# A change to a kernel

A Trainium2 kernel in Tile for eight cores. Each change is traced through the code before it is run; then its result is given, and at the end why.

## The inputs

From the reference program:

~~~python
D_MODEL = 1024
BATCH = 1
SEQ = 2048
DEPTH = 1
GRID_W = 64
CTX_LEN = 256
D_MIX = D_MODEL
D_CONF = D_MIX // 4
D_SC = D_MIX // 4
GLA_HEADS = 4
GLA_DK = D_MIX // 4 // GLA_HEADS
GLA_DV = D_MIX // 2 // GLA_HEADS
GLA_RANK = 16
GLA_TAU = 16.0
GLA_CHUNK = 32
CONF_K = 31
SC_K = 3
N_EXPERTS = 16
EC_FACTOR = 2
D_EXPERT = D_MODEL
EPS = 1e-6
CONF_IN = 2 * D_CONF
GLA_QK = GLA_HEADS * GLA_DK
GLA_V = GLA_HEADS * GLA_DV
SC_IN = 3 * D_SC
OFF_Q = CONF_IN
OFF_K = OFF_Q + GLA_QK
OFF_V = OFF_K + GLA_QK
OFF_AF = OFF_V + GLA_V
OFF_AB = OFF_AF + GLA_RANK
OFF_R = OFF_AB + GLA_RANK
OFF_SC = OFF_R + GLA_V
D_IN = OFF_SC + SC_IN
SPLITS = [OFF_Q, OFF_K, OFF_V, OFF_AF, OFF_AB, OFF_R, OFF_SC]
kernel_name = 'hybrid_conformer_gla_shortconv_ec_moe_dit'
~~~

The reference program's inputs, by name, type and shape, before any split over the cores:

~~~text
x: bfloat16 [1, 2048, 1024]
c: bfloat16 [1, 1024]
ctx: bfloat16 [1, 256, 1024]
c_ctx: bfloat16 [1024]
ada_w: bfloat16 [1, 1024, 6144]
ada_b: bfloat16 [1, 6144]
norm1_w: bfloat16 [1, 1024]
norm2_w: bfloat16 [1, 1024]
w_in: bfloat16 [1, 1024, 2848]
conf_dw_w: bfloat16 [1, 31, 256]
conf_dw_b: bfloat16 [1, 256]
conf_ln_w: bfloat16 [1, 256]
conf_ln_b: bfloat16 [1, 256]
gla_wa_f: bfloat16 [1, 16, 256]
gla_ba_f: bfloat16 [1, 256]
gla_wa_b: bfloat16 [1, 16, 256]
gla_ba_b: bfloat16 [1, 256]
gla_gn_w: bfloat16 [1, 512]
sc_w: bfloat16 [1, 3, 256]
sc_b: bfloat16 [1, 256]
w_out: bfloat16 [1, 1024, 1024]
router_w: bfloat16 [1, 1024, 16]
exp_w1: bfloat16 [1, 16, 1024, 1024]
exp_w3: bfloat16 [1, 16, 1024, 1024]
exp_w2: bfloat16 [1, 16, 1024, 1024]
final_norm_w: bfloat16 [1024]
~~~

## The kernel

This version passes the check below. Parts that the changes do not touch are left out, as marked.

~~~python
import numpy as np
import ml_dtypes
import concourse.bass as bass
from concourse import mybir
from concourse.libnrt import PhysicalAddress, get_dma_mask_from_physical, logical_to_physical_core_id
BF = mybir.dt.bfloat16
F16 = mybir.dt.float16
F32 = mybir.dt.float32
I32 = mybir.dt.int32
U32 = mybir.dt.uint32
A = mybir.AluOpType
AF = mybir.ActivationFunctionType
AX = mybir.AxisListType
P = 128
D = 1024
KT = 8
SEQ = 2048
TOK = 256
CAP = 256
WIN = 64
EPS = 1e-6
GROUPS = [list(range(8))]
O_Q, O_K, O_V, O_AF, O_R, O_SC, D_IN = 512, 768, 1024, 1536, 1568, 2080, 2848
def input_shard_spec():
    ax = ("core_a", "core_b", "hbm")
    return {
        "ada_w": (None, None, ax),
        "exp_w1": (None, ax, None, None),
        "exp_w3": (None, ax, None, None),
        "exp_w2": (None, ax, None, None),
    }
def _pid_table():
    rows = np.zeros((8, 170), np.float32)
    for r in range(8):
# ... lines 35 to 55 left out
    return rows
def _mask34():
    m = np.zeros((8, 96), np.float32)
    for r in range(8):
        f, b = float(r < 4), float(r >= 4)
        m[r, 0:16] = f
        m[r, 16:32] = b
        m[r, 32] = f
        m[r, 33] = b
        m[r, 64:96] = m[r, 0:32]
    return m
def kernel(tc, ins, outs):
    nc = tc.nc
    V, S, G, T, SY = nc.vector, nc.scalar, nc.gpsimd, nc.tensor, nc.sync
# ... lines 70 to 72 left out
    eye = np.eye(P, dtype=np.float32)
# ... lines 74 to 77 left out
    cb = np.concatenate([eye, wd, trl, blk, np.tile(np.arange(256)[None, :], (P, 1))], 1).astype(bf)
# ... lines 79 to 103 left out
    modr = nc.dram_tensor("modr", [8, P], F32)
    h2_all = nc.dram_tensor("h2_all", [SEQ, D], F16)
    ysend = [nc.dram_tensor("ysend%d" % e, [8 * WIN, D if e == 0 else D // 2], BF) for e in range(3)]
    def allgather(dst, src, pattern, local=False):
        with tc.collective(replica_groups=GROUPS, shared_outs=[dst], sems=1) as cc:
            (rv,) = cc.sems
            inc = cc.remote_dma_broadcast_einops(dst, src, remote_sem=rv, repeat=pattern)
            cc.wait_inc(rv, inc, acquire=[dst])
    def alltoall(dst, src, pattern):
        with tc.collective(replica_groups=GROUPS, shared_outs=[dst], sems=1) as cc:
            (rv,) = cc.sems
            inc = cc.remote_dma_broadcast_einops(dst, src, remote_sem=rv, rearrange=pattern)
            cc.wait_inc(rv, inc, acquire=[dst])
    with tc.sbuf_pool(name="const", bufs=1) as cp, tc.sbuf_pool(name="big", bufs=1) as wp, \
            tc.sbuf_pool(name="keep", bufs=1) as kp:
        cbt = cp.tile([P, 4 * P + 256], BF, name="cbt")
        ident = cbt[:, 0:P]
# ... lines 121 to 123 left out
        iota = cbt[:, 4 * P:4 * P + 256]
        par = cp.tile([P, P], BF, name="par")
        par2 = cp.tile([P, P], BF, name="par2")
        pidt = cp.tile([P, 170], F32, name="pidt")
        ltm = cp.tile([P, 2 * P], I32, name="ltm")
        cft = cp.tile([P, 8], F32, name="cft")
        selt = cp.tile([6, P + 2], BF, name="selt")
        tvt = cp.tile([P, 16, 3], BF, name="tvt")
        d0t = cp.tile([P, 64], F32, name="d0t")
        ones2 = cp.tile([P, 256], BF, name="ones2")
        ones = ones2[:, 0:P]
        onef = cp.tile([P, P], F32, name="onef")
        eps = cp.tile([P, 1], F32, name="eps")
        one1 = cp.tile([P, 1], F32, name="one1")
        epso = cp.tile([P, 1], F32, name="epso")
        zrow = cp.tile([P, D], BF, name="zrow")
        dum = cp.tile([P, 1], F32, name="dum")
        M5b = kp.tile([P, D], F32, name="M5b")
        FNb = kp.tile([P, D], BF, name="FNb")
        rw = kp.tile([P, KT, 16], BF, name="rw")
        with tc.sbuf_pool(name="mix", bufs=1) as mp, tc.psum_pool(name="ps1", bufs=1) as pp:
            def ps():
                return pp.tile([P, 512], F32, name="mm", tag="mm", bufs=4)
            def pstr(dt=F16):
                return pp.tile([P, 1024], dt, name="tr", tag="tr", bufs=2)
            tc_ms = tc.manual_schedule(engines={mybir.EngineType.PE, mybir.EngineType.Activation, mybir.EngineType.DVE, mybir.EngineType.SP, mybir.EngineType.Pool})
            tc_ms.__enter__()
            adat = wp.tile([P, KT, 768], BF, name="adat", offset=49152)
            xt = mp.tile([P, 2, D], BF, name="xt", tag="t_sc")
            xh = mp.tile([2, D], BF, name="xh", tag="t_xh")
            cx = mp.tile([P, 2, D], BF, name="cx", tag="t_cx")
            xsrc = ins["x"][0]
            winA = wp.tile([P, KT, 1056], BF, name="winA", offset=0)
# ... lines 157 to 178 left out
            wap = mp.tile([96, 4, P], BF, name="wap")
            wac = mp.tile([96, 64], BF, name="wac")
            wac2 = mp.tile([96, 2, 64], BF, name="wac2")
            m34 = mp.tile([96, 1], F32, name="m34")
            aT = mp.tile([96, 512], F16, name="aT")
            Pp = mp.tile([P, 5, 257], F32, name="Pp")
# ... lines 185 to 199 left out
            parT = cp.tile([P, P], F32, name="parT")
            idf16 = cp.tile([P, P], F16, name="idf16")
            idf32 = cp.tile([P, P], F32, name="idf32")
            ss = mp.tile([P, 5], F32, name="ss")
# ... lines 204 to 207 left out
            sT = mp.tile([P, 16], F32, name="sT")
            S.activation(out=sT[:], in_=parT[:, 0:16], func=AF.Silu)
            S.preload_act_table_set("natural_log_exp_and_others")
            shl = mp.tile([P, 4, 8], BF, name="shl")
# ... lines 212 to 222 left out
            msb = mp.tile([P, 6, 2], F32, name="msb")
            mtmp = mp.tile([P, 6, 2], F32, name="mtmp")
# ... lines 225 to 227 left out
            mall = cp.tile([P, 8, 6, 2], F32, name="mall")
            allgather(mall[:], msb[:], "R p q c -> S p R q c")
            winC = wp.tile([P, KT, 512], BF, name="winC", offset=16896)
            winR = wp.tile([P, KT, 512], BF, name="winR", offset=25088)
            winS = wp.tile([P, KT, 768], BF, name="winS", offset=33280)
            wck = mp.tile([P, KT, 2, 64], BF, name="wck", tag="t_wck")
            wcv = mp.tile([P, KT, P], BF, name="wcv", tag="t_wcv")
# ... lines 235 to 258 left out
            xT = kp.tile([P, KT, 258], BF, name="xT", tag="xT")
            rs = mp.tile([P, 5], F32, name="rs")
            junk = wp.tile([P, D], BF, name="junk", offset=71680)
            junk2 = wp.tile([P, D], BF, name="junk2", offset=73728)
# ... lines 263 to 266 left out
            S.activation(out=rs[:, 0:3], in_=rs[:, 0:3], func=AF.Exp, scale=-0.5)
            def xtrans(k2):
                t = pstr(BF)
                for u in range(2):
                    k = 2 * k2 + u
                    for i in range(2):
                        T.transpose(t[:, u * 258 + i * P:u * 258 + (i + 1) * P], xt[:, i, k * P:(k + 1) * P], ident)
                    T.transpose(t[:, u * 258 + 256:u * 258 + 258], xh[0:2, k * P:(k + 1) * P], ident[0:2, 0:2])
                o_ = xT[:, 2 * k2:2 * k2 + 2, :].rearrange("p a n -> p (a n)")
                if k2 < 2:
                    S.activation(out=o_, in_=t[:, 0:516], func=AF.Copy)
                else:
                    V.tensor_copy(o_, t[:, 0:516])
# ... lines 280 to 287 left out
            dgr = wp.tile([P, 2, 3, P], BF, name="dgr", offset=65536 + 4096)
# ... lines 289 to 292 left out
            rsb = mp.tile([P, 1024], F32, name="rsb", tag="tB")
# ... lines 294 to 301 left out
            ssc = mp.tile([P, 2], F32, name="ssc")
            S.activation(out=junk[:], in_=cx[:, 0, :], func=AF.Square, accum_out=ssc[:, 0:1])
            xrt = mp.tile([P, KT * 258], F32, name="xr", tag="tX")
            xr = xrt[:].rearrange("p (k n) -> p k n", k=KT)
            def xrm(E, k2):
                E.tensor_tensor(out=xr[:, 2 * k2:2 * k2 + 2, :], in0=xT[:, 2 * k2:2 * k2 + 2, :], in1=rsb[:, 0:258].unsqueeze(1).to_broadcast([P, 2, 258]), op=A.mult)
            xrm(G, 1)
            xrm(V, 0)
            mod = cp.tile([P, 48, 2], F32, name="mod")
            V.tensor_tensor(out=mod[:], in0=mall[:].rearrange("p r q c -> p (r q) c"),
                            in1=parT[:, 32:80].unsqueeze(2).to_broadcast([P, 48, 2]), op=A.add)
            g1 = cp.tile([P, 8, 2], F32, name="g1")
            V.scalar_tensor_tensor(out=g1[:], in0=mod[:, 8:16, :], scalar=1.0,
                                   in1=parT[:, 16:24].unsqueeze(2).to_broadcast([P, 8, 2]), op0=A.add, op1=A.mult)
            xrm(G, 3)
            xrm(V, 2)
            cxn = wp.tile([P, 2, D], F16, name="cxn", offset=65536)
# ... lines 319 to 321 left out
            hT = mp.tile([P, 2, KT, 258], F16, name="hT")
            hcT = mp.tile([P, KT, 256], F16, name="hcT", tag="t_hc")
            hxt = mp.tile([P, 1024], F32, name="hxt", tag="tC")
# ... lines 325 to 333 left out
            for i in range(2):
                G.tensor_scalar(out=cxn[:, i, :], in0=cx[:, i, :], scalar1=ssc[:, i:i + 1], scalar2=None, op0=A.mult)
            def proj(o_, w_, cols, n=256):
                for k in range(2 * KT):
                    T.matmul(o_, lhsT=w_[:, k // 2, cols], rhs=hT[:, k % 2, k // 2, 0:n], start=(k == 0), stop=(k == 2 * KT - 1))
# ... lines 339 to 345 left out
            lea = wp.tile([P, 5, 256], F32, name="lea", offset=57088)
            pz4 = pp.tile([P, 4, 256], F32, name="pz4", tag="oT", bufs=1)
            for dp in range(4):
                T.matmul(pz4[:, dp, :], lhsT=wap[:, dp, :], rhs=aT[:, 0:256], start=True, stop=True)
            qf = mp.tile([P, 2, 256], F32, name="qf")
            kf = mp.tile([P, 2, 256], F32, name="kf")
            qk16 = mp.tile([P, 2, 2, 256], F16, name="qk16")
            q16, k16 = qk16[:, 0, :, :], qk16[:, 1, :, :]
            def qkout(pr, pq_, pk_):
                S.activation(out=qf[:, pr, :], in_=pq_, func=AF.Copy, scale=0.125 / 64)
                S.activation(out=kf[:, pr, :], in_=pk_, func=AF.Copy)
                V.tensor_copy(qk16[:, 0, pr, :], qf[:, pr, :])
                V.tensor_copy(qk16[:, 1, pr, :], kf[:, pr, :])
# ... lines 359 to 363 left out
            for k4 in range(2):
# ... lines 365 to 368 left out
                ctt.append(t)
            def scan(dp, zsrc):
                V.scalar_tensor_tensor(out=lea[:, dp, :], in0=zsrc, scalar=0.0, in1=lea[:, dp, :], op0=A.min, op1=A.subtract)
                lr = lea[:, dp, ::-1] if dp in (2, 3) else lea[:, dp, :]
                V.tensor_tensor_scan(out=Pp[:, dp, 1:257], data0=ones2[:], data1=lr, initial=0.0, op0=A.mult, op1=A.add)
# ... lines 374 to 376 left out
            dT = mp.tile([P, 4, 256], F32, name="dT", tag="tA")
            V.tensor_tensor(out=dT[:], in0=Pm, in1=Pp[:, 0:4, 256:257].to_broadcast([P, 4, 256]), op=A.subtract)
            for k in range(KT):
                S.activation(out=hcT[:, k, :], in_=ctt[k // 4][:, (k % 4) * 256:(k % 4 + 1) * 256], func=AF.Identity, scale=g1[:, k, 1:2], bias=mod[:, k, 1:2])
            pq1 = ps()
            proj(pq1[:, 0:256], winA, slice(P, 2 * P))
            proj(pq1[:, 256:512], winA, slice(256 + P, 256 + 2 * P))
            vt = mp.tile([P, 2, 512], F16, name="vt")
            pvs = []
            def vproj(tt):
                pv = ps()
                for k in range(2 * KT):
                    T.matmul(pv[:], lhsT=hT[:, k % 2, k // 2, tt * P:(tt + 1) * P], rhs=winA[:, k // 2, O_V - O_Q:O_V - O_Q + 512], start=(k == 0), stop=(k == 2 * KT - 1))
                pvs.append(pv)
# ... lines 391 to 395 left out
            par2T = cp.tile([P, 80], F32, name="par2T")
# ... lines 397 to 399 left out
            cdg = [wp.tile([P, 31, P], BF, name="cdg%d" % ct, offset=(86016, 49152)[ct]) for ct in range(2)]
            cwt = mp.tile([P, 2, 31], F32, name="cwt")
            G.memset(zrow[:], 0.0)
            zp = mp.tile([P, 2, 4, 94], F16, name="zp")
# ... lines 404 to 408 left out
            gsb = mp.tile([P, 4], F32, name="gsb")
            V.tensor_copy(gsb[:], Pp[:, 0:4, 256])
            gall = mp.tile([P, 8, 4], F32, name="gall")
# ... lines 412 to 423 left out
            Pm = Pp[:, 0:4, 1:257]
            def dmul(out_f, k_f, e_f, out_b, k_b, e_b):
                V.tensor_tensor(out=out_f, in0=k_f, in1=e_f, op=A.mult)
                V.tensor_tensor(out=out_b, in0=k_b, in1=e_b, op=A.mult)
            kk = mp.tile([P, 4, 640], F16, name="kk")
            ek = wp.tile([P, 4, 640], F16, name="ek", offset=65536)
            eo = wp.tile([P, 4, 448], F16, name="eo", offset=65536 + 5120)
            S.activation(out=ek[:, :, 384:640], in_=dT[:], func=AF.Exp, scale=-1.0 / 16)
            ec1 = wp.tile([P, 256], F32, name="ec1", offset=62208)
# ... lines 433 to 435 left out
            ec2 = wp.tile([P, 256], F32, name="ec2", offset=63232)
# ... lines 437 to 447 left out
            kcT = mp.tile([P, 256], F16, name="kcT")
            V.tensor_tensor(out=kcT[:], in0=pk[:, 0:256], in1=ec2[:], op=A.mult)
            vc = mp.tile([P, 2, P], F16, name="vc")
            V.tensor_copy(vc[:], pv[:, 0:256].rearrange("p (t v) -> p t v", t=2))
            kt_tok = wp.tile([P, 2, 5, P], F16, name="kt_tok", offset=45568)
# ... lines 453 to 458 left out
            usb = mp.tile([P, 5, P], F16, name="usb", tag="t_xh")
            uall = wp.tile([P, 8, 5, P], F16, name="uall", offset=75776)
# ... lines 461 to 473 left out
            allgather(uall[:], usb[:], "R p d v -> S p R d v")
            def conf(ct):
                pc = ps()
                proj(pc[:, 256:512], winC, slice(256 + ct * P, 256 + (ct + 1) * P))
                proj(pc[:, 0:256], winC, slice(ct * P, (ct + 1) * P))
                return pc
            pcs = [conf(0), conf(1)]
            dkt = mp.tile([P, KT * 258], F32, name="dk", tag="tX")
# ... lines 482 to 487 left out
            dq = mp.tile([P, 4, 256], F32, name="dq", tag="tB")
            V.tensor_tensor(out=dq[:, :, 0:192].rearrange("p a (i n) -> p a i n", i=3), in0=Pm[:, :, 64:256].rearrange("p a (i n) -> p a i n", i=3),
                            in1=Pp[:, 0:4, 64:256:64].unsqueeze(3).to_broadcast([P, 4, 3, 64]), op=A.subtract)
            dd = mp.tile([P, 4, 256], F32, name="dd", tag="tC")
# ... lines 492 to 495 left out
            edq = wp.tile([P, 4, 256], F32, name="edq", offset=93952)
            edk = mp.tile([P, 4, 256], F32, name="edk", tag="tA")
# ... lines 498 to 500 left out
            cw = mp.tile([P, 4, 9, 8], F32, name="cw")
# ... lines 502 to 505 left out
            cl = mp.tile([P, 4, 9], F32, name="cl")
# ... lines 507 to 511 left out
            for ct in range(2):
                sg_ = wp.tile([P, 256], F32, name="sg_%d" % ct, offset=64256)
# ... lines 514 to 516 left out
            mixT = mp.tile([P, KT, 256], F16, name="mixT", tag="t_hc")
            def shortconv(ct):
# ... lines 519 to 521 left out
                cg = wp.tile([P, 258], F32, name="cg%d" % ct, offset=45568)
                S.activation(out=cg[:], in_=pg[:, 0:258], func=AF.Copy)
                zs = wp.tile([P, 258], F32, name="zs%d" % ct, offset=46656)
# ... lines 525 to 528 left out
                acc = wp.tile([P, 256], F32, name="acc%d" % ct, offset=47744)
# ... lines 530 to 534 left out
            qo = wp.tile([P, 4, 2, 256], F16, name="qo", offset=8192)
            qd = wp.tile([P, 4, 2, 256], F32, name="qd", offset=0)
            kd = wp.tile([P, 4, 256], F32, name="kd", offset=12288)
            qst = mp.tile([P, 4, 256], F16, name="qst")
# ... lines 539 to 553 left out
            dg = wp.tile([P, 36, P], F16, name="dg", offset=65536)
            G.tensor_tensor(out=dg[:], in0=ident.unsqueeze(1).to_broadcast([P, 36, P]),
                            in1=cl[:].rearrange("p a b -> p (a b)").unsqueeze(2).to_broadcast([P, 36, P]), op=A.mult)
            pcv = pp.tile([P, 512], F32, name="pcv", tag="tr", bufs=2)
# ... lines 558 to 561 left out
            zc = mp.tile([P, 2, 256], F32, name="zc", tag="t_wck")
            zcb = wp.tile([P, 2, 256], F16, name="zcb", offset=23872)
# ... lines 564 to 566 left out
            oT = pp.tile([P, 4, 256], F32, name="oT", tag="oT", bufs=1)
            sc = mp.tile([P, 2, 2, 2, 256], F16, name="sc", tag="t_sc")
            def scores(pr):
                so = [ps(), ps()]
                sd = pp.tile([P, 512], F32, name="sd", tag="tr", bufs=2)
# ... lines 572 to 609 left out
            wo = wp.tile([P, KT, D], BF, name="wo", offset=49152)
            SY.dma_start(out=wo[:], in_=ins["w_out"][0].rearrange("(k p) n -> p k n", p=P))
            ew = {}
            def expert_load(e, i, off, after=None):
                nm = ("exp_w1", "exp_w3", "exp_w2")[i]
                t = wp.tile([P, KT, D], BF, name="%s_%d" % (nm, e), offset=off)
                if after is not None:
                    G.tensor_copy(t[0:1, 0, 0:1], after)
                SY.dma_start(out=t[:], in_=ins[nm][0, e].rearrange("(k p) n -> p k n", p=P))
                ew[e, i] = t
            for e in range(3):
                w_ = D if e == 0 else D // 2
                SY.dma_start(out=ysend[e][:, :].rearrange("(b p) d -> p b d", p=P),
                             in_=zrow[:, 0:w_].unsqueeze(1).to_broadcast([P, 4, w_]))
# ... lines 624 to 629 left out
            zsq = mp.tile([P, 2, 256], BF, name="zsq")
            S.activation(out=zsq[:], in_=zc[:], func=AF.Square)
            uctx = mp.tile([P, 4, P], F16, name="uctx", tag="t_uc")
# ... lines 633 to 641 left out
            sin = mp.tile([P, 2, 4, P], F16, name="sin")
# ... lines 643 to 646 left out
            rg = mp.tile([P, 4, 256], F16, name="rg", tag="t_wcv")
            def rproj(rr):
                pr_ = ps()
                for i in range(2):
                    proj(pr_[:, i * 256:(i + 1) * 256], winR, slice((2 * rr + i) * P, (2 * rr + i + 1) * P))
                return pr_
            prs = [rproj(0)]
            S.preload_act_table_set("natural_log_exp_and_others")
            osq = mp.tile([P, 4, 256], F16, name="osq", tag="t_xh")
# ... lines 656 to 665 left out
            rso5 = mp.tile([P, 5, 256], F32, name="rso5")
# ... lines 667 to 677 left out
            m5s = mp.tile([8, P], F32, name="m5s")
# ... lines 679 to 697 left out
            for rr in range(2):
                hs2 = slice(2 * rr, 2 * rr + 2)
                S.activation(out=rg[:, hs2, :].rearrange("p a n -> p (a n)"), in_=prs[rr][:], func=AF.Silu)
                V.tensor_tensor(out=mixT[:, 2 + 2 * rr:4 + 2 * rr, :], in0=rg[:, hs2, :], in1=rso[:, hs2, :], op=A.mult)
            S.preload_act_table_set("natural_log_exp_and_others")
            x1t = kp.tile([P, KT, 256], F32, name="x1T")
            xsq = mp.tile([P, KT, 256], BF, name="xsq", tag="t_sc")
            g2 = cp.tile([P, 8], F32, name="g2")
            V.scalar_tensor_tensor(out=g2[:], in0=mod[:, 32:40, 0], scalar=1.0, in1=parT[:, 24:32], op0=A.add, op1=A.mult)
            x1g = mp.tile([P, KT * 258], F32, name="x1g", tag="tX")
            pys = [ps() for _ in range(4)]
            for kg in ((0, 1, 6, 7), (2, 3, 4, 5)):
                for dt2 in range(4):
                    py = pys[dt2]
                    for u in range(2):
                        dt_ = 2 * dt2 + u
                        for k in kg:
                            T.matmul(py[:, u * 256:(u + 1) * 256], lhsT=wo[:, k, dt_ * P:(dt_ + 1) * P], rhs=mixT[:, k, :],
                                     start=(k == 0 and u == 0), stop=True, skip_group_check=True)
                    if kg[0] == 2:
                        for u in range(2):
                            dt_ = 2 * dt2 + u
                            V.scalar_tensor_tensor(out=x1t[:, dt_, :], in0=py[:, u * 256:(u + 1) * 256], scalar=mod[:, 16 + dt_, 0:1], in1=xT[:, dt_, 0:256], op0=A.mult, op1=A.add)
                        S.activation(out=xsq[:, 2 * dt2:2 * dt2 + 2, :], in_=x1t[:, 2 * dt2:2 * dt2 + 2, :], func=AF.Square)
            pss = ps()
            for k in range(KT):
                T.matmul(pss[:, 0:256], lhsT=ones, rhs=xsq[:, k, :], start=(k == 0), stop=(k == KT - 1))
            rs2 = mp.tile([P, 1024], F32, name="rs2", tag="tA")[:, 0:256]
            S.activation(out=rs2, in_=pss[:, 0:256], func=AF.Ln, scale=1.0 / D, bias=eps[:])
            S.activation(out=rs2, in_=rs2, func=AF.Exp, scale=-0.5)
            h2T = kp.tile([P, KT, 258], F16, name="h2T", tag="xT")
            plT = pp.tile([P, 512], F32, name="mm", tag="mm", bufs=4)
# ... lines 730 to 736 left out
            aff = kp.tile([P, 2, 16], F32, name="aff")
            plv = plT[:, 0:32].rearrange("p (t e) -> p t e", t=2)
            fes = mp.tile([P, 1024], F32, name="fes", tag="tB")
            mx, sm = fes[:, 0:2], fes[:, 2:4]
            rmv = fes[:, 32:64].rearrange("p (t s e) -> p t s e", t=2, e=2)
            V.tensor_reduce(out=mx, in_=plv, axis=AX.X, op=A.max)
            V.tensor_tensor(out=aff[:], in0=plv, in1=mx.unsqueeze(2).to_broadcast([P, 2, 16]), op=A.subtract)
            S.activation(out=aff[:], in_=aff[:], func=AF.Exp)
            V.tensor_reduce(out=sm, in_=aff[:], axis=AX.X, op=A.add)
            V.reciprocal(out=sm, in_=sm)
            V.tensor_tensor(out=aff[:], in0=aff[:], in1=sm.unsqueeze(2).to_broadcast([P, 2, 16]), op=A.mult)
            a3 = mp.tile([P, 2, 8, 3, 2], BF, name="a3", tag="t_xh")
            afv = aff[:].rearrange("p t (s e) -> p t s e", e=2)
            V.tensor_copy(a3[:, :, :, 0, :], afv)
            V.tensor_tensor(out=rmv, in0=afv, in1=a3[:, :, :, 0, :], op=A.subtract)
            V.tensor_copy(a3[:, :, :, 1, :], rmv)
            V.tensor_tensor(out=rmv, in0=rmv, in1=a3[:, :, :, 1, :], op=A.subtract)
            V.tensor_copy(a3[:, :, :, 2, :], rmv)
            a3T = mp.tile([48, 256], BF, name="a3T", tag="t_uc")
# ... lines 756 to 759 left out
            row6 = wp.tile([6, 8, 256], BF, name="row6", offset=49152)
            h2 = wp.tile([P, 2, D], F16, name="h2", offset=53248)
            alltoall(row6[:], a3T[:], "R (S c) t -> S c R t")
            for tt in range(2):
# ... lines 764 to 766 left out
                S.activation(out=h2[:, tt, :], in_=t[:], func=AF.Copy)
            allgather(h2_all[:, :].rearrange("(r t p) d -> p r t d", r=8, t=2), h2[:], "R p t d -> S p R t d")
            tc_ms.__exit__(None, None, None)
        expert_load(1, 0, 65536)
        expert_load(1, 1, 81920)
        with tc.sbuf_pool(name="moe", bufs=1) as mp, tc.sbuf_pool(name="moew", bufs=2) as m2:
            slots = mp.tile([P, 4, 4], F32, name="slots")
            pT = mp.tile([P, 2, 4, 256], BF, name="pT")
            x1 = mp.tile([P, 2, D], F32, name="x1")
            with tc.psum_pool(name="ps2", bufs=1) as pp:
                def ps():
                    return pp.tile([P, 512], F32, name="mm", tag="mm", bufs=2)
                def pstr(dt=F16):
                    return pp.tile([P, 1024], dt, name="tr", tag="tr", bufs=2)
                tc_m2 = tc.manual_schedule(engines={mybir.EngineType.PE, mybir.EngineType.Activation, mybir.EngineType.DVE})
                tc_m2.__enter__()
                def x1_tok(tt, hf):
                    px1 = ps()
                    for k in range(4):
                        T.matmul(px1[:, k * P:(k + 1) * P], lhsT=x1t[:, hf * 4 + k, tt * P:(tt + 1) * P], rhs=idf32[:], start=True, stop=True)
                    return x1[:, tt, hf * 512:(hf + 1) * 512], px1
# ... lines 788 to 791 left out
                Atj = mp.tile([P, 2, 16], F32, name="Atj")
                V.tensor_copy(Atj[:], pA[:, 0:32].rearrange("p (j e) -> p e j", e=2))
                big = [pp.tile([P, 1024], F32, name="big%d" % i, tag="big%d" % i, bufs=1) for i in range(2)]
                for q in range(4):
                    T.matmul(big[q // 2][:, (q % 2) * 512:(q % 2 + 1) * 512], lhsT=selt[:, 0:P], rhs=row6[:, 2 * q:2 * q + 2, :].rearrange("p r t -> p (r t)"), start=True, stop=True)
                lo = mp.tile([P, 1], F32, name="lo")
                base = mp.tile([P, 1], F32, name="base")
                thr = mp.tile([P, 1], I32, name="thr")
                cnt = mp.tile([P, 1], F32, name="cnt")
                flg = mp.tile([P, 1], BF, name="flg")
                V.memset(lo[:], 0.0)
                cj = mp.tile([P, 1024], BF, name="cj", tag="t_ob")
                ca = mp.tile([P, 1024], BF, name="ca", tag="t_j2")
                sga = mp.tile([P, 1], F32, name="sga")
                V.tensor_scalar(out=thr[:], in0=cft[:, 1:2], scalar1=float(1 << 24), scalar2=None, op0=A.mult)
                for ps_i in range(4):
# ... lines 808 to 816 left out
                    pend = x1_tok(ps_i // 2, ps_i % 2)
                    V.tensor_scalar(out=lo[:], in0=lo[:], scalar1=-st, scalar2=None, op0=A.add)
                    V.scalar_tensor_tensor(out=lo[:], in0=pn[:, 0:1], scalar=st, in1=lo[:], op0=A.mult, op1=A.add)
                    if ps_i < 3:
                        V.scalar_tensor_tensor(out=thr[:], in0=cft[:, 1:2], scalar=st / 64, in1=lo[:], op0=A.mult, op1=A.add)
                S.activation(out=pend[0], in_=pend[1][:], func=AF.Copy)
                lo2 = mp.tile([P, 2], F32, name="lo2")
                V.tensor_scalar(out=lo2[:], in0=cft[:, 2:4], scalar1=lo[:], scalar2=None, op0=A.mult)
                pt_ = ps()
                T.matmul(pt_[:, 0:2], lhsT=onef[:], rhs=lo2[:], start=True, stop=True)
                th = mp.tile([P, 2, 2], I32, name="th")
                V.tensor_copy(th[:, 0, :], pt_[:, 0:2])
                V.tensor_scalar(out=th[:, 1, :], in0=pt_[:, 0:2], scalar1=64.0, scalar2=None, op0=A.add)
                mk = mp.tile([P, 2, 2, 16], BF, name="mk")
                mge = mp.tile([P, 2, 16], BF, name="mge")
# ... lines 832 to 838 left out
                inc = mp.tile([P, 4, 16], F32, name="inc")
                incf = inc[:].rearrange("p a j -> p (a j)")
                V.tensor_tensor_scan(out=incf, data0=d0t[:], data1=pc_[:, 64:128], initial=0.0, op0=A.mult, op1=A.add)
                need = mp.tile([P, 2], F32, name="need")
                V.tensor_scalar(out=need[:], in0=inc[:, 0:2, 15], scalar1=-1.0, scalar2=float(CAP), op0=A.mult, op1=A.add)
                V.tensor_scalar(out=need[:], in0=need[:], scalar1=0.0, scalar2=None, op0=A.max)
                off = mp.tile([P, 4, 16], F32, name="off")
                V.tensor_tensor(out=off[:].rearrange("p a j -> p (a j)"), in0=incf, in1=pc_[:, 64:128], op=A.subtract)
                pos = mp.tile([P, 4, 16], F32, name="pos")
                V.tensor_tensor(out=pos[:].rearrange("p a j -> p (a j)"), in0=off[:].rearrange("p a j -> p (a j)"), in1=pc_[:, 0:64], op=A.add)
                nb = need[:].unsqueeze(2).to_broadcast([P, 2, 16])
                sel_ = mp.tile([P, 2, 16], F32, name="sel_")
# ... lines 851 to 857 left out
                slm = mp.tile([P, 2, 16], F32, name="slm")
                V.scalar_tensor_tensor(out=slm[:], in0=pos[:, 0:2, :], scalar=1.0, in1=sel_[:], op0=A.add, op1=A.mult)
                V.tensor_scalar(out=slm[:], in0=slm[:], scalar1=-1.0, scalar2=None, op0=A.add)
                lp = mp.tile([P, 2, 16], F32, name="lp")
# ... lines 862 to 865 left out
                lps = mp.tile([P, 8, 2, 2], BF, name="lps")
                V.tensor_scalar(out=lps[:].rearrange("p s t e -> p e s t"), in0=lp[:].rearrange("p e (s t) -> p e s t", t=2), scalar1=-1.0, scalar2=None, op0=A.add)
                hi_ = mp.tile([P, 2, 16], F32, name="hi_")
                V.tensor_scalar(out=hi_[:], in0=slm[:], scalar1=float(P), scalar2=None, op0=A.is_ge)
                V.scalar_tensor_tensor(out=slm[:], in0=hi_[:], scalar=-float(P), in1=slm[:], op0=A.mult, op1=A.add)
                tv4 = mp.tile([P, 2, 16, 2, 4], BF, name="tv4")
                tvl = mp.tile([P, 2, 16, 4], BF, name="tvl")
# ... lines 873 to 878 left out
                idx = mp.tile([P, 4], U32, name="idx")
                dst = mp.tile([P, 4], U32, name="dst")
                dsf = mp.tile([P, 4, 2], F32, name="dsf")
                xss = []
                for e in range(2):
                    oh = mp.tile([P, 16, P], BF, name="oh%d" % e, tag="t_oh", bufs=2)
# ... lines 885 to 891 left out
                    for s_ in range(2 * e, 2 * e + 2):
                        xs = m2.tile([P, D], F16, name="xs", bufs=4)
                        G.indirect_dma_start(out=xs[:], out_offset=None, in_=h2_all[:, :],
                                             in_offset=bass.IndirectOffsetOnAxis(ap=idx[:, s_:s_ + 1], axis=0))
                        xss.append(xs)
                V.tensor_scalar(out=dsf[:, :, 0], in0=slots[:, :, 2], scalar1=float(WIN), scalar2=-1.0, op0=A.mult, op1=A.add)
                V.tensor_tensor(out=dsf[:, :, 0], in0=dsf[:, :, 0], in1=slots[:, :, 3], op=A.add)
                V.tensor_scalar(out=dsf[:, :, 1], in0=slots[:, :, 3], scalar1=float(WIN), scalar2=65536.0, op0=A.is_gt, op1=A.mult)
                V.tensor_tensor(out=dst[:], in0=dsf[:, :, 0], in1=dsf[:, :, 1], op=A.add)
                lpr = mp.tile([P, 8, 2, 2], BF, name="lpr")
                alltoall(lpr[:], lps[:], "R p S t e -> S p R t e")
                tc_m2.__exit__(None, None, None)
                xsT = mp.tile([P, KT, 512], F16, name="xsT")
            with tc.psum_pool(name="ps3", bufs=1) as pp:
                tc_m3 = tc.manual_schedule(engines={mybir.EngineType.PE, mybir.EngineType.Activation, mybir.EngineType.DVE})
                tc_m3.__enter__()
                S.activation(out=dum[:], in_=slots[:, 3, 0:1], func=AF.Silu, scale=0.0)
                def xst(e):
                    for u in range(2):
                        s_ = 2 * e + u
                        t = pp.tile([P, 1024], F16, name="tr", tag="tr", bufs=2)
                        for k in range(KT):
                            T.transpose(t[:, k * P:(k + 1) * P], xss[s_][:, k * P:(k + 1) * P], idf16[:])
                        tv_ = t[:].rearrange("p (k n) -> p k n", k=KT)
                        if u:
                            V.tensor_copy(xsT[:, :, s_ * P:(s_ + 1) * P], tv_)
                        else:
                            S.activation(out=xsT[:, :, s_ * P:(s_ + 1) * P], in_=tv_, func=AF.Copy)
                pqs, lfs = {}, {}
                def combine_pq(tt, e):
                    if e == 0:
                        pqs[tt] = m2.tile([P, 2, 4, 8, 16], BF, name="pq", bufs=1)
                        lfs[tt] = m2.tile([P, 8, 2], F32, name="lf")
                        V.tensor_copy(lfs[tt][:], lpr[:, :, tt, :])
                    pq, lf = pqs[tt], lfs[tt]
                    V.tensor_tensor(out=pq[:, e].rearrange("p h r l -> p r h l"), in0=iota[:, 0:WIN].rearrange("p (h l) -> p h l", h=4).unsqueeze(1).to_broadcast([P, 8, 4, 16]),
                                    in1=lf[:, :, e].unsqueeze(2).unsqueeze(3).to_broadcast([P, 8, 4, 16]), op=A.is_equal)
                    V.tensor_tensor(out=pq[:, e], in0=pq[:, e], in1=aff[:, tt, e:16:2].unsqueeze(1).unsqueeze(3).to_broadcast([P, 4, 8, 16]), op=A.mult)
                def combine_pT(tt):
                    t = pp.tile([P, 1024], BF, name="tr", tag="tr", bufs=2)
                    for e in range(2):
                        for h in range(4):
                            T.transpose(t[:, (4 * e + h) * P:(4 * e + h + 1) * P], pqs[tt][:, e, h, :, :].rearrange("p r l -> p (r l)"), ident)
                    V.tensor_copy(pT[:, :, :, tt * P:(tt + 1) * P], t[:].rearrange("p (e h n) -> p e h n", e=2, h=4))
                ew1, ew3, ew2 = [[ew.get((e, i)) for e in range(2)] for i in range(3)]
                yr = [mp.tile([P, 4, D], BF, name="yr0", tag="t_yr0")]
                yh = [mp.tile([P, 4, D // 2], BF, name="yh%d" % hf) for hf in range(2)]
                xst(0)
                for e in range(2):
                    hid = m2.tile([P, KT, 256], BF, name="hid")
                    for f in range(KT):
                        if e == 0 and f == 4:
                            xst(1)
                            expert_load(1, 2, 49152, after=xsT[0:1, 0, 384:385])
# ... lines 946 to 948 left out
                        ph = pp.tile([P, 512], F32, name="ph", tag="ph", bufs=3)
# ... lines 950 to 953 left out
                        sl = m2.tile([P, 256], BF, name="sl")
# ... lines 955 to 958 left out
                    def down(s_, hf, o_):
                        py = pp.tile([P, 512], F32, name="py", tag="py", bufs=2)
                        for f in range(KT):
                            T.matmul(py[:], lhsT=hid[:, f, s_ * P:(s_ + 1) * P], rhs=ew2[e][:, f, hf * 512:(hf + 1) * 512],
                                     start=(f == 0), stop=(f == KT - 1))
                        V.tensor_tensor(out=o_, in0=py[:], in1=M5b[:, hf * 512:(hf + 1) * 512], op=A.mult)
                    def scatter(q, s_, i_):
                        G.indirect_dma_start(out=ysend[q][:, :], out_offset=bass.IndirectOffsetOnAxis(ap=dst[:, e * 2 + s_:e * 2 + s_ + 1], axis=0),
                                             in_=i_, in_offset=None, bounds_check=8 * WIN - 1, oob_is_err=False)
                    def send(q, o_):
                        alltoall(o_, ysend[q][:, :].rearrange("(s h l) d -> s h l d", s=8, h=4), "R S h l d -> S (R l) h d")
                    if e == 0:
                        for s_ in range(2):
                            ys = m2.tile([P, D], BF, name="ys")
                            for hf in range(2):
                                down(s_, hf, ys[:, hf * 512:(hf + 1) * 512])
                            scatter(0, s_, ys[:])
                        send(0, yr[0][:])
                    else:
                        for hf in range(2):
                            for s_ in range(2):
                                ys = m2.tile([P, D], BF, name="ys")
                                down(s_, hf, ys[:, 0:512])
                                scatter(1 + hf, s_, ys[:, 0:512])
                            send(1 + hf, yh[hf][:])
                S.preload_act_table_set("natural_log_exp_and_others")
                acc = [pp.tile([P, 512], F32, name="ph", tag="ph", bufs=3) for _ in range(3)] + [pp.tile([P, 512], F32, name="py", tag="py", bufs=2)]
                for e in range(2):
                    for hf in range(2):
                        for tt in range(2):
                            for h in range(4):
                                T.matmul(acc[2 * tt + hf][:], lhsT=pT[:, e, h, tt * P:(tt + 1) * P], rhs=yh[hf][:, h, :] if e else yr[0][:, h, hf * 512:(hf + 1) * 512],
                                         start=(e == 0 and h == 0), stop=(e == 1 and h == 3), skip_group_check=True)
                ob = mp.tile([P, 2, D], BF, name="ob", tag="t_ob")
                xf = wp.tile([P, 2, D], F32, name="xf", offset=32768)
                osb = [[wp.tile([P, 4, D], BF, name="osb%d%d" % (tt, g), offset=16384 * tt + 8192 * g) for g in range(2)] for tt in range(2)]
                ss = mp.tile([P, 2, 2], F32, name="ss3")
                rs = mp.tile([P, 2], F32, name="rs3")
                for tt in range(2):
                    junk = mp.tile([P, D], F32, name="junk2", tag="t_j2")
# ... lines 999 to 1035 left out
~~~

## The check

Each version is built for the chip and then run in the instruction-level simulator with its race detector on. The run must end, and the outputs must be finite and agree with the reference within bounds. A version can fail by a data race, a semaphore race, a deadlock, NaN or inf, wrong values, a read of memory that it has not written, or a refusal by the build. The simulator fills memory that was never written with NaN and refuses most reads of bytes that still belong to an earlier tile. Tile gives a tile its slot at its first write; tiles of one tag take their slots in the order in which the code first writes them, while other ready work may be reordered; a deadlock over slots is found when the kernel is built.

## Change 1, to the kernel above

~~~diff
--- before.py
+++ after.py
@@ -17,10 +17,13 @@
 SEQ = 2048
 TOK = 256
 CAP = 256
-WIN = 64
+WIN = 32
+HW = WIN // 16
+OVF = CAP - WIN
 EPS = 1e-6
 GROUPS = [list(range(8))]
 O_Q, O_K, O_V, O_AF, O_R, O_SC, D_IN = 512, 768, 1024, 1536, 1568, 2080, 2848
+DBG = None
 def input_shard_spec():
     ax = ("core_a", "core_b", "hbm")
     return {
@@ -70,6 +73,12 @@
     out = outs[0]
     bf = ml_dtypes.bfloat16
     pid = nc.partition_id()
+    def dbg(name, ap):
+        if DBG is None:
+            return
+        d = nc.dram_tensor("dbg_" + name, list(ap.shape), ap.dtype)
+        SY.dma_start(out=d[tuple(slice(None) for _ in ap.shape)], in_=ap)
+        DBG[name] = "dbg_" + name
     eye = np.eye(P, dtype=np.float32)
     wd = np.ones((P, P), np.float32) + eye
     lt = (np.arange(P)[None, :] < np.arange(P)[:, None]).astype(np.int32)
@@ -104,6 +113,8 @@
     modr = nc.dram_tensor("modr", [8, P], F32)
     h2_all = nc.dram_tensor("h2_all", [SEQ, D], F16)
     ysend = [nc.dram_tensor("ysend%d" % e, [8 * WIN, D if e == 0 else D // 2], BF) for e in range(3)]
+    ovf = [nc.dram_tensor("ovf%d" % e, [8 * OVF, D], BF) for e in range(2)]
+    ovr = [nc.dram_tensor("ovr%d" % e, [8 * OVF, D], BF) for e in range(2)]
     def allgather(dst, src, pattern, local=False):
         with tc.collective(replica_groups=GROUPS, shared_outs=[dst], sems=1) as cc:
             (rv,) = cc.sems
@@ -310,6 +321,7 @@
             mod = cp.tile([P, 48, 2], F32, name="mod")
             V.tensor_tensor(out=mod[:], in0=mall[:].rearrange("p r q c -> p (r q) c"),
                             in1=parT[:, 32:80].unsqueeze(2).to_broadcast([P, 48, 2]), op=A.add)
+            dbg("mod", mod[:])
             g1 = cp.tile([P, 8, 2], F32, name="g1")
             V.scalar_tensor_tensor(out=g1[:], in0=mod[:, 8:16, :], scalar=1.0,
                                    in1=parT[:, 16:24].unsqueeze(2).to_broadcast([P, 8, 2]), op0=A.add, op1=A.mult)
@@ -378,6 +390,7 @@
             V.tensor_tensor(out=dT[:], in0=Pm, in1=Pp[:, 0:4, 256:257].to_broadcast([P, 4, 256]), op=A.subtract)
             for k in range(KT):
                 S.activation(out=hcT[:, k, :], in_=ctt[k // 4][:, (k % 4) * 256:(k % 4 + 1) * 256], func=AF.Identity, scale=g1[:, k, 1:2], bias=mod[:, k, 1:2])
+            dbg("hcT", hcT[:])
             pq1 = ps()
             proj(pq1[:, 0:256], winA, slice(P, 2 * P))
             proj(pq1[:, 256:512], winA, slice(256 + P, 256 + 2 * P))
@@ -620,7 +633,7 @@
             for e in range(3):
                 w_ = D if e == 0 else D // 2
                 SY.dma_start(out=ysend[e][:, :].rearrange("(b p) d -> p b d", p=P),
-                             in_=zrow[:, 0:w_].unsqueeze(1).to_broadcast([P, 4, w_]))
+                             in_=zrow[:, 0:w_].unsqueeze(1).to_broadcast([P, HW, w_]))
             expert_load(0, 0, 0)
             pmu = ps()
             for ct in range(2):
@@ -699,6 +712,7 @@
                 hs2 = slice(2 * rr, 2 * rr + 2)
                 S.activation(out=rg[:, hs2, :].rearrange("p a n -> p (a n)"), in_=prs[rr][:], func=AF.Silu)
                 V.tensor_tensor(out=mixT[:, 2 + 2 * rr:4 + 2 * rr, :], in0=rg[:, hs2, :], in1=rso[:, hs2, :], op=A.mult)
+            dbg("mixT", mixT[:])
             S.preload_act_table_set("natural_log_exp_and_others")
             x1t = kp.tile([P, KT, 256], F32, name="x1T")
             xsq = mp.tile([P, KT, 256], BF, name="xsq", tag="t_sc")
@@ -719,6 +733,7 @@
                             dt_ = 2 * dt2 + u
                             V.scalar_tensor_tensor(out=x1t[:, dt_, :], in0=py[:, u * 256:(u + 1) * 256], scalar=mod[:, 16 + dt_, 0:1], in1=xT[:, dt_, 0:256], op0=A.mult, op1=A.add)
                         S.activation(out=xsq[:, 2 * dt2:2 * dt2 + 2, :], in_=x1t[:, 2 * dt2:2 * dt2 + 2, :], func=AF.Square)
+            dbg("x1T", x1t[:])
             pss = ps()
             for k in range(KT):
                 T.matmul(pss[:, 0:256], lhsT=ones, rhs=xsq[:, k, :], start=(k == 0), stop=(k == KT - 1))
@@ -745,6 +760,7 @@
             V.tensor_reduce(out=sm, in_=aff[:], axis=AX.X, op=A.add)
             V.reciprocal(out=sm, in_=sm)
             V.tensor_tensor(out=aff[:], in0=aff[:], in1=sm.unsqueeze(2).to_broadcast([P, 2, 16]), op=A.mult)
+            dbg("aff", aff[:])
             a3 = mp.tile([P, 2, 8, 3, 2], BF, name="a3", tag="t_xh")
             afv = aff[:].rearrange("p t (s e) -> p t s e", e=2)
             V.tensor_copy(a3[:, :, :, 0, :], afv)
@@ -771,7 +787,7 @@
         expert_load(1, 1, 81920)
         with tc.sbuf_pool(name="moe", bufs=1) as mp, tc.sbuf_pool(name="moew", bufs=2) as m2:
             slots = mp.tile([P, 4, 4], F32, name="slots")
-            pT = mp.tile([P, 2, 4, 256], BF, name="pT")
+            pT = mp.tile([P, 2, HW, 256], BF, name="pT")
             x1 = mp.tile([P, 2, D], F32, name="x1")
             with tc.psum_pool(name="ps2", bufs=1) as pp:
                 def ps():
@@ -820,6 +836,7 @@
                     if ps_i < 3:
                         V.scalar_tensor_tensor(out=thr[:], in0=cft[:, 1:2], scalar=st / 64, in1=lo[:], op0=A.mult, op1=A.add)
                 S.activation(out=pend[0], in_=pend[1][:], func=AF.Copy)
+                dbg("lo", lo[:])
                 lo2 = mp.tile([P, 2], F32, name="lo2")
                 V.tensor_scalar(out=lo2[:], in0=cft[:, 2:4], scalar1=lo[:], scalar2=None, op0=A.mult)
                 pt_ = ps()
@@ -894,12 +911,21 @@
                         G.indirect_dma_start(out=xs[:], out_offset=None, in_=h2_all[:, :],
                                              in_offset=bass.IndirectOffsetOnAxis(ap=idx[:, s_:s_ + 1], axis=0))
                         xss.append(xs)
+                dbg("slots", slots[:])
                 V.tensor_scalar(out=dsf[:, :, 0], in0=slots[:, :, 2], scalar1=float(WIN), scalar2=-1.0, op0=A.mult, op1=A.add)
                 V.tensor_tensor(out=dsf[:, :, 0], in0=dsf[:, :, 0], in1=slots[:, :, 3], op=A.add)
                 V.tensor_scalar(out=dsf[:, :, 1], in0=slots[:, :, 3], scalar1=float(WIN), scalar2=65536.0, op0=A.is_gt, op1=A.mult)
                 V.tensor_tensor(out=dst[:], in0=dsf[:, :, 0], in1=dsf[:, :, 1], op=A.add)
+                cn = mp.tile([1, 2, 8], F32, name="cn")
+                cmx = mp.tile([1, 1], F32, name="cmx")
+                call = mp.tile([1, 8], F32, name="call")
+                cmi = mp.tile([1, 1], I32, name="cmi")
+                V.tensor_tensor(out=cn[:, :, 0:7], in0=off[0:1, 0:2, 2:16:2], in1=off[0:1, 0:2, 0:14:2], op=A.subtract)
+                V.tensor_scalar(out=cn[:, :, 7:8], in0=off[0:1, 0:2, 14:15], scalar1=-1.0, scalar2=float(CAP), op0=A.mult, op1=A.add)
+                V.tensor_reduce(out=cmx[:], in_=cn[:].rearrange("p e r -> p (e r)"), axis=AX.X, op=A.max)
                 lpr = mp.tile([P, 8, 2, 2], BF, name="lpr")
                 alltoall(lpr[:], lps[:], "R p S t e -> S p R t e")
+                allgather(call[:], cmx[:], "R p n -> S p (R n)")
                 tc_m2.__exit__(None, None, None)
                 xsT = mp.tile([P, KT, 512], F16, name="xsT")
             with tc.psum_pool(name="ps3", bufs=1) as pp:
@@ -920,22 +946,23 @@
                 pqs, lfs = {}, {}
                 def combine_pq(tt, e):
                     if e == 0:
-                        pqs[tt] = m2.tile([P, 2, 4, 8, 16], BF, name="pq", bufs=1)
+                        pqs[tt] = m2.tile([P, 2, HW, 8, 16], BF, name="pq", bufs=1)
                         lfs[tt] = m2.tile([P, 8, 2], F32, name="lf")
                         V.tensor_copy(lfs[tt][:], lpr[:, :, tt, :])
                     pq, lf = pqs[tt], lfs[tt]
-                    V.tensor_tensor(out=pq[:, e].rearrange("p h r l -> p r h l"), in0=iota[:, 0:WIN].rearrange("p (h l) -> p h l", h=4).unsqueeze(1).to_broadcast([P, 8, 4, 16]),
-                                    in1=lf[:, :, e].unsqueeze(2).unsqueeze(3).to_broadcast([P, 8, 4, 16]), op=A.is_equal)
-                    V.tensor_tensor(out=pq[:, e], in0=pq[:, e], in1=aff[:, tt, e:16:2].unsqueeze(1).unsqueeze(3).to_broadcast([P, 4, 8, 16]), op=A.mult)
+                    V.tensor_tensor(out=pq[:, e].rearrange("p h r l -> p r h l"), in0=iota[:, 0:WIN].rearrange("p (h l) -> p h l", h=HW).unsqueeze(1).to_broadcast([P, 8, HW, 16]),
+                                    in1=lf[:, :, e].unsqueeze(2).unsqueeze(3).to_broadcast([P, 8, HW, 16]), op=A.is_equal)
+                    V.tensor_tensor(out=pq[:, e], in0=pq[:, e], in1=aff[:, tt, e:16:2].unsqueeze(1).unsqueeze(3).to_broadcast([P, HW, 8, 16]), op=A.mult)
                 def combine_pT(tt):
                     t = pp.tile([P, 1024], BF, name="tr", tag="tr", bufs=2)
                     for e in range(2):
-                        for h in range(4):
-                            T.transpose(t[:, (4 * e + h) * P:(4 * e + h + 1) * P], pqs[tt][:, e, h, :, :].rearrange("p r l -> p (r l)"), ident)
-                    V.tensor_copy(pT[:, :, :, tt * P:(tt + 1) * P], t[:].rearrange("p (e h n) -> p e h n", e=2, h=4))
+                        for h in range(HW):
+                            T.transpose(t[:, (HW * e + h) * P:(HW * e + h + 1) * P], pqs[tt][:, e, h, :, :].rearrange("p r l -> p (r l)"), ident)
+                    V.tensor_copy(pT[:, :, :, tt * P:(tt + 1) * P], t[:, 0:2 * HW * P].rearrange("p (e h n) -> p e h n", e=2, h=HW))
                 ew1, ew3, ew2 = [[ew.get((e, i)) for e in range(2)] for i in range(3)]
-                yr = [mp.tile([P, 4, D], BF, name="yr0", tag="t_yr0")]
-                yh = [mp.tile([P, 4, D // 2], BF, name="yh%d" % hf) for hf in range(2)]
+                yr = [mp.tile([P, HW, D], BF, name="yr0", tag="t_yr0")]
+                yh = [mp.tile([P, HW, D // 2], BF, name="yh%d" % hf) for hf in range(2)]
+                ysk = [[mp.tile([P, D], BF, name="ys0%d" % s_) for s_ in range(2)], [wp.tile([P, D], BF, name="ys1%d" % s_, offset=45056 + 2048 * s_) for s_ in range(2)]]
                 xst(0)
                 for e in range(2):
                     hid = m2.tile([P, KT, 256], BF, name="hid")
@@ -966,10 +993,10 @@
                         G.indirect_dma_start(out=ysend[q][:, :], out_offset=bass.IndirectOffsetOnAxis(ap=dst[:, e * 2 + s_:e * 2 + s_ + 1], axis=0),
                                              in_=i_, in_offset=None, bounds_check=8 * WIN - 1, oob_is_err=False)
                     def send(q, o_):
-                        alltoall(o_, ysend[q][:, :].rearrange("(s h l) d -> s h l d", s=8, h=4), "R S h l d -> S (R l) h d")
+                        alltoall(o_, ysend[q][:, :].rearrange("(s h l) d -> s h l d", s=8, h=HW), "R S h l d -> S (R l) h d")
                     if e == 0:
                         for s_ in range(2):
-                            ys = m2.tile([P, D], BF, name="ys")
+                            ys = ysk[0][s_]
                             for hf in range(2):
                                 down(s_, hf, ys[:, hf * 512:(hf + 1) * 512])
                             scatter(0, s_, ys[:])
@@ -977,18 +1004,51 @@
                     else:
                         for hf in range(2):
                             for s_ in range(2):
-                                ys = m2.tile([P, D], BF, name="ys")
-                                down(s_, hf, ys[:, 0:512])
-                                scatter(1 + hf, s_, ys[:, 0:512])
+                                ys = ysk[1][s_][:, hf * 512:(hf + 1) * 512]
+                                down(s_, hf, ys)
+                                scatter(1 + hf, s_, ys)
                             send(1 + hf, yh[hf][:])
+                V.tensor_reduce(out=cmi[:], in_=call[:], axis=AX.X, op=A.max)
+                most = nc.values_load(cmi[0:1, 0:1], min_val=0, max_val=CAP)
+                with tc.If(most > WIN):
+                    of = mp.tile([P, 2, 32], F32, name="of")
+                    od = mp.tile([P, 4], U32, name="od")
+                    gi = mp.tile([P, 32], U32, name="gi")
+                    V.tensor_scalar(out=of[:, 0, 0:4], in0=slots[:, :, 3], scalar1=float(WIN), scalar2=65536.0, op0=A.is_le, op1=A.mult)
+                    V.scalar_tensor_tensor(out=of[:, 0, 0:4], in0=slots[:, :, 2], scalar=float(OVF), in1=of[:, 0, 0:4], op0=A.mult, op1=A.add)
+                    V.scalar_tensor_tensor(out=of[:, 0, 0:4], in0=slots[:, :, 3], scalar=float(-WIN - 1), in1=of[:, 0, 0:4], op0=A.add, op1=A.add)
+                    V.tensor_scalar(out=of[:, 0, 0:4], in0=of[:, 0, 0:4], scalar1=0.0, scalar2=None, op0=A.max)
+                    V.tensor_copy(od[:], of[:, 0, 0:4])
+                    lpv = lpr[:].rearrange("p r t e -> p r (t e)")
+                    o0 = of[:, 0, :].rearrange("p (r q) -> p r q", r=8)
+                    o1 = of[:, 1, :].rearrange("p (r q) -> p r q", r=8)
+                    V.tensor_copy(o0, lpv)
+                    V.tensor_scalar(out=o1, in0=o0, scalar1=float(WIN), scalar2=65536.0, op0=A.is_lt, op1=A.mult)
+                    V.scalar_tensor_tensor(out=o1, in0=tvt[:, 0:16:2, 2].unsqueeze(2).to_broadcast([P, 8, 4]), scalar=float(OVF), in1=o1, op0=A.mult, op1=A.add)
+                    V.scalar_tensor_tensor(out=o1, in0=o0, scalar=float(-WIN), in1=o1, op0=A.add, op1=A.add)
+                    V.tensor_scalar(out=o1, in0=o1, scalar1=0.0, scalar2=None, op0=A.max)
+                    V.tensor_copy(gi[:], of[:, 1, :])
+                    for e in range(2):
+                        for s_ in range(2):
+                            G.indirect_dma_start(out=ovf[e][:, :], out_offset=bass.IndirectOffsetOnAxis(ap=od[:, 2 * e + s_:2 * e + s_ + 1], axis=0),
+                                                 in_=ysk[e][s_][:], in_offset=None, bounds_check=8 * OVF - 1, oob_is_err=False)
+                        alltoall(ovr[e][:, :].rearrange("(r w) d -> w r d", r=8), ovf[e][:, :], "R (S w) d -> S w R d")
+                        for r in range(8):
+                            for tt in range(2):
+                                gr = wp.tile([P, D], BF, name="gr%d%d%d" % (e, r, tt), offset=40960 + 2048 * tt)
+                                V.memset(gr[:], 0.0)
+                                c_ = 4 * r + 2 * tt + e
+                                G.indirect_dma_start(out=gr[:], out_offset=None, in_=ovr[e][:, :],
+                                                     in_offset=bass.IndirectOffsetOnAxis(ap=gi[:, c_:c_ + 1], axis=0), bounds_check=8 * OVF - 1, oob_is_err=False)
+                                V.scalar_tensor_tensor(out=x1[:, tt, :], in0=gr[:], scalar=aff[:, tt, 2 * r + e:2 * r + e + 1], in1=x1[:, tt, :], op0=A.mult, op1=A.add)
                 S.preload_act_table_set("natural_log_exp_and_others")
                 acc = [pp.tile([P, 512], F32, name="ph", tag="ph", bufs=3) for _ in range(3)] + [pp.tile([P, 512], F32, name="py", tag="py", bufs=2)]
                 for e in range(2):
                     for hf in range(2):
                         for tt in range(2):
-                            for h in range(4):
+                            for h in range(HW):
                                 T.matmul(acc[2 * tt + hf][:], lhsT=pT[:, e, h, tt * P:(tt + 1) * P], rhs=yh[hf][:, h, :] if e else yr[0][:, h, hf * 512:(hf + 1) * 512],
-                                         start=(e == 0 and h == 0), stop=(e == 1 and h == 3), skip_group_check=True)
+                                         start=(e == 0 and h == 0), stop=(e == 1 and h == HW - 1), skip_group_check=True)
                 ob = mp.tile([P, 2, D], BF, name="ob", tag="t_ob")
                 xf = wp.tile([P, 2, D], F32, name="xf", offset=32768)
                 osb = [[wp.tile([P, 4, D], BF, name="osb%d%d" % (tt, g), offset=16384 * tt + 8192 * g) for g in range(2)] for tt in range(2)]
~~~

### Trace

1. The diff in order.
 - Constants: WIN 64 to 32, HW = 2, OVF = 224, DBG = None.
 - `dbg` helper and seven calls (mod, hcT, mixT, x1T, aff, lo, slots).
 - DRAM `ovf[e]`, `ovr[e]`, each [1792, 1024] BF. `ysend` becomes [256, ...], and its zero fill takes HW blocks.
 - `pT`, `pq`, `yr`, `yh`, the transposes, `send` and the last matmuls use HW for 4.
 - New `cn`, `cmx`, `call`, `cmi`, and one allgather of `cmx`.
 - `ys` (rotating, m2) replaced by the kept tiles `ysk`: two in mp, two in wp at 45056 and 47104.
 - New `values_load` and `tc.If`, holding overflow scatters, two alltoalls, 32 gathers and adds into `x1`.

2. dbg: `if DBG is None: return` comes first, so no instruction is added.

3. Zero fill of `ysend`. "(b p) d -> p b d" with p=128 over 256 rows gives b=2, matching `[P, HW, w_]`. All rows are written.

4. Window scatter. `dst` = rank*32 - 1 + slots3, plus 65536 where slots3 > 32. For slots3=1, rank 0 the row is 0; for slots3=32, rank 7 it is 255, the bound `8 * WIN - 1`. For slots3=33 the row is above 65536 and dropped. No window row is shared.

5. Receive side. `send` splits 256 = 8*2*16, and (R l) = 128 partitions with h=2 fits `yr0` [128,2,1024] and `yh` [128,2,512]. In `pq`, iota 0..31 splits into h=2, l=16. Transposes land at block 2e+h, columns 0..511, and the copy reads exactly `t[:, 0:2 * HW * P]`. A local position of 32 or more, or -1, matches no iota value and gives zero weight. The last trip e=1, h=1 carries stop.

6. Is the largest count right? `cn[:, :, 0:7]` takes off[2..14 step 2] minus off[0..12 step 2], seven each. Rank 0 is off[2]-off[0]; rank 3 is off[8]-off[6]; rank 7 is 256-off[14]. `off` is written on all partitions, so partition 0 is defined. Lines 851 to 857, where tie handling may alter `off`, are left out; no guess is made. The max reduce is on VectorE in SBUF.

7. `call` receives eight values through `acquire=[dst]`; all are sent by `cmx`, written just before. `cmi` is an I32 max of whole numbers up to 256, exact in fp32 arithmetic. Every core obtains the same eight numbers, so every core takes the same branch. Could one core enter alone and hang in the alltoall? The shared maximum closes that question. An average of 256/8 = 32 rows per rank means that any imbalance at all takes the branch, so it must be assumed to execute.

8. `ysk` space. Does 45056..49152 belong to another tile? Expert weights take 16384 bytes each. The printed loads sit at 0, 49152, 65536 and 81920; the offsets of (0,1) and (0,2) are left out, but 16384 and 32768 are what remains below 49152. A weight at 32768 belongs to expert 0. The first write of `ys10` is the e=1 `down`, after all e=0 matmuls in the listed PE order, so the old tile's last reader precedes it and Tile makes the write wait for it. `gr` covers 40960..45056, `xf` 32768..40960, `osb` 0..32768: disjoint from `ysk[1]`.

9. `ysk` lifetime. e=0 writes ys00 and ys01 in full, hf 0 and 1, before scatter. e=1 fills columns 0..511 at hf=0 and 512..1023 at hf=1; the overflow scatter reads all 1024 afterwards. The hf=0 scatter reads only the first half, so the hf=1 write does not overlap it. The removed rotation leaves no waiter on "ys".

10. Space in mp and m2: `pT` loses 2048, `yr0` 4096, `yh` 4096, `pq` 1024, `ys` 4096; `ys00` and `ys01` add 4096 and the small tiles well under 3 KiB. It shrinks.

11. Overflow send index. od = rank*224 + slots3 - 33, plus 65536 when slots3 <= 32. slots3=33 gives rank*224+0; slots3=256 at rank 7 gives 1568+223 = 1791, the bound. For slots3=1 at rank 0: 65536-32 = 65504, dropped. The max with 0 never acts on a kept row. `of` row 0 is reused by `o0` only after `od` is copied, a dependency Tile sees.

12. Overflow receive index. lpr[p,r,t,e] flattens to q = 2t+e; `c_ = 4 * r + 2 * tt + e` agrees. gi = r*224 + lp - 32, with 65536 added for lp < 32, unselected -1 included. ovr row R*224+w holds core R's ovf row S*224+w by "R (S w) d -> S w R d". This matches if `tvt[:, 2r, 2]` is r; its filling is left out, but `slots[:, :, 2]` serves as a rank in the same manner.

13. Who writes `ovf`? Only the two scatters, at overflow rows. The alltoall reads all 1792 rows, most never written. Where do the NaN bytes go? They are copied by DMA to `ovr`. Gathers name only rows with lp >= 32, which the sender scattered; other indices exceed the bound. `V.memset(gr[:], 0.0)` covers skipped partitions. No arithmetic meets a NaN. Whether a bare DMA of unwritten DRAM bytes is itself refused is the open point; the stated check fills such memory with NaN and refuses reads of bytes still owned by an earlier tile, which these DRAM tensors do not have.

14. Ordering of scatter against alltoall, and of alltoall against gather. The Trainium skill's DMA page says that two DMAs on one queue are not ordered and that the completion semaphore is needed. Tile tracks `ovf` as it tracks `ysend`, and `wait_inc(... acquire=[dst])` guards `ovr`. Each e has its own tensors, so e=1 does not overwrite e=0.

15. `gr` loop: trips r=0, 4, 7 reuse 40960 and 43008 alternately; memset, gather, then VectorE add. The next memset depends on the previous add, all tracked. The add uses aff column 2r+e, expert e of core r, on local token partition p, and `x1` was filled in all four quarters earlier. The use of `x1` in the output lies in left-out lines; its name and shape fit the residual. `M5b` is already applied in `down`, so the scale is consistent.

16. Operand legality. The VectorE operands of the branch are in SBUF; the gather and scatter are issued from GpSimd, as the same skill page requires for indirect DMA. A collective inside `tc.If` is new, and nothing printed shows a one-sided wait.

17. Weighing: index arithmetic, shapes, slots and branch agreement close. The riskiest access is the alltoall of partly unwritten `ovf`; the bounded gather over a zeroed `gr` keeps it from the result. The conditional collective is the second risk. No certain fault stands, so a pass is the forecast, with NaN or an unwritten read the main alternative.

Verdict before the run: it passes the check (chance of passing: 58 in 100).

### Result

The version produced NaN or inf.

~~~text
concourse.bass_interp.WorkerFailure: Worker process crashed during simulation: 1 (exit code 1), 2 (exit code 1), 4 (exit code 1), 6 (exit code 1), 8 (exit code 1)
Worker 1 raised bass_rust.NonfiniteError: ovf0 has 229376 nan elements, 100%
(The other workers' errors are in this exception's `raised`, and on stderr.)
~~~

## Trying a fix

Step 13 names the read: `alltoall` pushes `ovf[e]`, of which only scattered overflow rows are written. Worker 1's 229376 elements of `ovf0` are 224 × 1024, one receiver's `OVF` slice, wholly unwritten. Both tensors need zeros before their scatters; inside the `tc.If` the fill runs only when needed.

~~~diff
--- before.py
+++ after.py
@@ -1030,4 +1030,7 @@
                     V.tensor_copy(gi[:], of[:, 1, :])
                     for e in range(2):
+                        SY.dma_start(out=ovf[e][:, :].rearrange("(b p) d -> p b d", p=P),
+                                     in_=zrow[:, 0:D].unsqueeze(1).to_broadcast([P, 8 * OVF // P, D]))
+                    for e in range(2):
                         for s_ in range(2):
                             G.indirect_dma_start(out=ovf[e][:, :], out_offset=bass.IndirectOffsetOnAxis(ap=od[:, 2 * e + s_:2 * e + s_ + 1], axis=0),
~~~

The 1792 rows split into 14 blocks of 128, so each fill covers its whole tensor, and Tile orders the scatters after it as it does for `ysend`. Every pushed slice is then finite, as is all of `ovr`. No on-chip space is added. The remaining risk is what the crash hid: collectives inside `tc.If`, the gathers into `gr`, and the left-out handling of `off`. A pass is more likely than not. Chance of passing: 66 in 100.

The patched version passed the check.

The run confirms that zeros in `ovf[e]` satisfy the check. They only quiet it: by the printed index arithmetic, and if `tvt[:, 2r, 2]` is r, no gather uses a row that holds nothing but the fill. The patched version was not run on a chip. The failing run reached the alltoall of `ovf0`, so the branch and its collectives were exercised here too. No run tested the fill of `ovf1` alone.

## Why change 1 failed

The check demands finite bytes in the source of this alltoall, whether or not any later index uses them. One expert's 256 rows cannot exceed 32 in all eight ranks (8*33 = 264), so some slice of each `ovf[e]` is certain to get no row. Before the change the only such buffer was `ysend`, filled from `zrow`. If `tvt[:, 2r, 2]` is r, NaN never reaches arithmetic.

On a chip. Only the checker objects to this; by the code and the pages no harm to the result on a chip follows (not run).

The trace in hindsight. Step 13 went wrong. It found the access ("The alltoall reads all 1792 rows, most never written") and set it aside because "No arithmetic meets a NaN". It called the refusal of a bare DMA of unwritten bytes "the open point". It quoted the NaN fill, but weighed a refusal only against bytes "owned by an earlier tile". The point was not open: the check printed above lists "a read of memory that it has not written" among the failures, beside NaN, and says that never-written memory holds NaN. Step 3 had noted that all rows of the sibling `ysend` are zero-filled; the new `ovf` had no such line. Together these showed the fault before the run.

Step 17 then ranked this as an alternative and said "No certain fault stands", although step 7 had already assumed the branch to execute. With a capacity of 256 over eight ranks and a window of 32, an entirely unwritten slice is certain on any core inside the branch, a count that step 13 did not make. The index arithmetic of steps 11 and 12 stands on recount; it is what keeps the NaN out of the result.

To carry over. When a new DRAM staging buffer is filled by a scatter that may leave rows unnamed, and is then sent whole, check that every row the send reads has a writer; under this check, NaN in the bfloat16 rows that an alltoall like this one reads fails even if no later index uses it.
